# A change to a kernel

A Trainium2 kernel in raw Bass. Each change is traced through the code before it is run; then its result is given, and at the end why.

## The inputs

From the reference program:

~~~python
D_MODEL = 1024
BATCH = 1
SEQ = 512
DEPTH = 2
CTX_LEN = 256
GRID_W = 64
HEAD_DIM = 64
N_HEADS = D_MODEL // HEAD_DIM
CONV_CH = D_MODEL // 2
FOURIER_CH = D_MODEL // 2
FOURIER_GROUP = 64
CONV_WIDTH = 3
WIN_ROWS = 8
WIN_COLS = 16
D_FF = 4 * D_MODEL
N_MOD = 6
EPS = 1e-6
N_META = 16
BLOCK = 128
META_PAD = BLOCK - N_META
ROPE_THETA = 10000.0
NORM_EPS = 1e-6
NEG_INF = -1e30
SWA_HEADS = D_MODEL // (2 * HEAD_DIM)
SWA_KV_HEADS = SWA_HEADS // 4
SWA_GROUP = SWA_HEADS // SWA_KV_HEADS
SWA_WINDOW = 128
SWA_WIDTH = SWA_HEADS * HEAD_DIM
SWA_KV_WIDTH = SWA_KV_HEADS * HEAD_DIM
CONV_CHANNELS = D_MODEL // 2
CONV_WIDTH_2 = 31
CONV_LN_EPS = 1e-5
SB_HEADS = D_MODEL // HEAD_DIM
SB_WIDTH = SB_HEADS * HEAD_DIM
AB_SPLITS = (SWA_WIDTH, SWA_KV_WIDTH, SWA_KV_WIDTH, SWA_WIDTH, 2 * CONV_CHANNELS, CONV_CHANNELS)
AB_IN = sum(AB_SPLITS)
AB_MIX = SWA_WIDTH + CONV_CHANNELS
SB_SPLITS = (SB_WIDTH, SB_WIDTH, SB_WIDTH, SB_WIDTH)
SB_IN = sum(SB_SPLITS)
def setup_inputs(seed=0):
    out = dict(first_inputs(seed))
    for name, value in second_inputs(seed + 1).items():
        if name != "x":
            out[name + "_2"] = value
    return out
def setup_inputs(seed=0):
    import zlib
    import numpy as np
    out = dict(_drawn_inputs(seed))
    spreads = {}
    factors = {'norm_mix_g': 3.977,
     'norm_mlp_g': 17.908,
     'na_q_g': 200.0,
     'na_k_g': 200.0,
     'na_rpb': 200.0,
     'ab_sinks_2': 200.0,
     'ab_conv_ln_b_2': 200.0,
     'meta_tokens_2': 5.068,
     'ab_pre_norm_2': 40.083,
     'ab_conv_b_2': 64.0,
     'ab_conv_ln_g_2': 64.0,
     'ab_post_norm_2': 64.0,
     'sb_pre_norm_2': 56.862,
     'sb_post_norm_2': 64.0,
     'ctx': 6.788,
     'c_ctx': 6.223,
     'na_w_qkv': 5.338,
     'na_w_out': 5.375}
    for name, (base, spread) in spreads.items():
        noise = np.random.default_rng([zlib.crc32(name.encode()), seed]).standard_normal(out[name].shape)
        drawn = base * np.exp(spread * noise) if base else spread * noise
        out[name] = __import__('jax').numpy.asarray(drawn.astype(out[name].dtype))
    for name, factor in factors.items():
        out[name] = (out[name] * factor).astype(out[name].dtype)
    return out
~~~

## The kernel

This version passes the check below. Parts that the changes do not touch are left out, as marked.

~~~python
from contextlib import ExitStack
import numpy as np
import concourse.bass as bass
from concourse import mybir
F32 = mybir.dt.float32
F32R = mybir.dt.float32r
ALU = mybir.AluOpType
ACT = mybir.ActivationFunctionType
AX_X = mybir.AxisListType.X
P = 128
D = 1024
KT_D = D // P
NX = 512
NC = 256
NM = 16
N1 = NX + NC
N2 = NX + NM
HD = 64
# ... lines 19 to 21 left out
D_FF = 4 * D
CHUNKS = D_FF // 512
HALF = D // 2
TAPS = 31
# ... lines 26 to 30 left out
SW = 776
# ... lines 32 to 39 left out
def ada_tiles():
    first = [(("in1", i), 0) for i, n in IN1_ADA.items() for _ in range(n)] + [(("out1", m), 0) for m in range(4) for _ in range(2)]
# ... lines 42 to 54 left out
def _order():
# ... lines 56 to 59 left out
    for layer in range(2):
# ... lines 61 to 71 left out
    def down(layer, c):
        for i in range(4):
            t(("down", layer, c, i))
    for layer in range(2):
# ... lines 76 to 107 left out
TILE = {key: i for i, key in enumerate(TILES)}
# ... lines 109 to 115 left out
def _groups():
    g = GROUPS.append
    def norm(r):
# ... lines 119 to 152 left out
    def down(layer, c):
# ... lines 154 to 203 left out
GROUP = {key: i for i, key in enumerate(GROUPS)}
# ... lines 205 to 208 left out
NH = (NX + NM) // 2
# ... lines 210 to 217 left out
def conv_plan():
    plan, done, spare = [[] for _ in range(26)], [0] * 4, 0.0
    for i in range(26):
        ready = [j for j in range(4) if i >= 2 * j + 2 and done[j] < TAPS]
        spare += 5.83 - 1.2 - 0.75 * (i < 8 and i % 2 or 9 <= i < 14) - 0.9 * (9 <= i < 14) if 2 <= i < 22 else 0
        n = 10 ** 6 if i == 25 else 4 if i >= 22 else int(spare / 0.77)
        while n > 0 and ready:
# ... lines 225 to 230 left out
            ready = [j for j in ready if done[j] < TAPS]
    return plan
CONV_PLAN = conv_plan()
VEC = {}
def _vec():
    at = 0
# ... lines 237 to 243 left out
CON = {}
def _con():
    at = 0
# ... lines 247 to 257 left out
def build(nc, stream, xT, ctxT, metaT, vecs, consts, d64, ropes, rpb, out):
    with ExitStack() as ctx:
        def sb(name, shape, dt=F32, scope=ctx):
            return scope.enter_context(nc.sbuf_tensor(name, shape, dt))
        def sem(name):
            return ctx.enter_context(nc.semaphore(name))
        def sems(name, n):
            return [sem(f"{name}{i}") for i in range(n)]
        XT = sb("XT", [P, KT_D, N1])
# ... lines 267 to 269 left out
        S = sb("S", [P, 4 * SW])
# ... lines 271 to 278 left out
        S0, S1, S2, S3 = (S[:, i * SW:(i + 1) * SW] for i in range(4))
        def v(name, j=None, n=1):
            at, width = VEC[name]
            return vec[:, at:at + width] if j is None else vec[:, at + j:at + j + n]
        def c_(name):
            at, width = CON[name]
            return con[:, at:at + width]
        with ExitStack() as s:
# ... lines 287 to 296 left out
            GH1 = sb("GH1", [P, KT_D, N1], F32R, s)
# ... lines 298 to 300 left out
            GL1 = sb("GL1", [P, KT_D, N1], F32R, s)
# ... lines 302 to 342 left out
        with ExitStack() as s:
            HH4 = sb("HH4", [P, KT_D, N2], F32R, s)
            HL4 = sb("HL4", [P, KT_D, N2], F32R, s)
            QR = sb("QR", [P, 4, N2], F32, s)
            KR = sb("KR", [P, 2, N2], F32, s)
# ... lines 348 to 352 left out
            SGA = sb("SGA", [P, 4, N2], F32, s)
            SGB = sb("SGB", [P, 4, N2], F32, s)
# ... lines 355 to 380 left out
        ps = ctx.enter_context(nc.psum_tensor("ps", [P, 8, 512], F32))
        def pair(g):
            q, kind = g % 4, GROUPS[g][0]
            flat = ps[:, 2 * q:2 * q + 2, :].rearrange("p b n -> p (b n)")
            half2 = kind in ("in3", "rot", "out3", "k4")
            return flat[:, 512 - N2 // 2:512 + N2 // 2] if half2 else flat
# ... lines 387 to 425 left out
        def sem(name):
            return ctx.enter_context(nc.semaphore(name))
# ... lines 428 to 445 left out
        ps_free = sems("ps_free", 4)
# ... lines 447 to 454 left out
        cond_zero = sem("cond_zero")
        cond_mul = sem("cond_mul")
# ... lines 457 to 462 stand in the diff
        h_ready = sem("h_ready")
        zpad_set = sem("zpad_set")
# ... lines 465 to 529 left out
        y_sq = sem("y_sq")
        y_sq_used = sem("y_sq_used")
        post_rstd = sem("post_rstd")
# ... lines 533 to 539 left out
        def turn(index, q=None, step=0):
            return index // 4 if q is None else index // 4 + (step // 4) * q
        def tile_turn(n, q=None, step=0):
            return turn(n - ADA_ALL, q, step)
        NORM_N = [N1, N1, N1, NX, N2, N2]
        NORM_H = [(HH1, HL1), (HH1, HL1), (HH2, HL2), (HH3, HL3), (HH4, HL4), (HH5, HL5)]
        NORM_G = ["gmix0", "gmlp0", "gmix1", "gmlp1", "pre3", "pre4"]
# ... lines 547 to 552 stand in the diff
            return [(t, min(P, n - t * P)) for t in range((n + P - 1) // P)]
        ROOT, RSTD = small[:, 16:22], small[:, 24:30]
        def wait_x(eng, r, j):
            if r == 0:
                eng.wait_ge(x_in, 16)
                eng.wait_ge(ctx_in, 16)
            elif r == 5:
                eng.wait_ge(x_done, j + 1)
            else:
                eng.wait_ge(ps_free[X_GROUP[r](j) % 4], turn(X_GROUP[r](j)) + 1)
            if r == 4:
                eng.wait_ge(meta_in, 16)
        def mod_col(layer, sec, j, e):
            at = 2 * (KT_D * sec + j) + e
            return mod[layer][:, at:at + 1]
        MLP_N = [N1, NX]
        MLP_H = [(HH1, HL1), (HH3, HL3)]
        MLP_T = [2 * 8, 2 * 8]
        MLP_G = [2 * 14, 2 * 12]
# ... lines 572 to 679 left out
        def _(pool):
# ... lines 681 to 699 left out
            def rotate(i):
                g = GROUP["rot", i]
                pool.wait_ge(ps_full[g % 4], turn(g) + 1)
                t, dst = (S0, S1)[i % 2][:, 0:N2], KR[:, 0, :] if i == 0 else QR[:, i - 1, :]
# ... lines 704 to 717 left out
            for k in range(NS):
# ... lines 719 to 721 left out
                nc.gpsimd.tensor_tensor(p, p, r.broadcast_to([P, 2, 512]), ALU.mult).then_inc(p_norm, 1)
# ... lines 723 to 725 left out
            for i in range(5):
                first, n = n, min(TILE["in3", 12 + i], TILE["in3", 2]) + 1
                split_tiles(first, n)
                rotate(i)
            for k in range(NU):
# ... lines 731 to 739 left out
                nc.gpsimd.tensor_tensor(p, p, r, ALU.mult).then_inc(sw_norm, 1)
            between = (TILE["out3", KT_D - 1] + 4) // 4 * 4
            split_tiles(TILE["out3", 2], between)
# ... lines 743 to 747 left out
        def _(act):
            AHEAD = 3
            def upper(n, q=None, st=0, sg=0):
                slot = n % 4
                act.wait_ge(raw_loaded[slot], 16 * tile_turn(n, q, st) + 16)
                if n >= ADA_ALL + 4:
# ... lines 754 to 758 left out
                    elif kind == "g4" or kind in ("q4", "k4") and i:
                        last = ("g", i) if kind == "g4" else ("q" if kind == "q4" else "k1", i - 1)
                        act.wait_ge(side_full, SIDE_AT[last] + 1)
                    else:
                        g = last_group(n - 4)
                        act.wait_ge(ps_full[g % 4], turn(g, q, sg) + 1)
                nc.scalar.activation(WH[:, slot, :], raw[:, slot, :], ACT.Copy).then_inc(hi_done[slot], 1)
# ... lines 766 to 768 left out
            def full(g, q=None, sg=0):
                act.wait_ge(ps_full[g % 4], turn(g, q, sg) + 1)
            def free(g, q=None, sg=0):
                act.wait_ge(ps_free[g % 4], turn(g, q, sg) + 1)
# ... lines 773 to 776 left out
            def root(g, n):
                full(g)
                for rows, a, b in token_parts(n):
# ... lines 780 to 791 stand in the diff
                for j in range(squared, KT_D):
                    square(r, j)
                root(GROUP["normc", r], n)
                after_squares()
                for j in range(KT_D):
# ... lines 797 to 799 left out
                    t = (S0, S1)[j % 2]
                    if NORM_MOD[r] is None:
                        nc.scalar.activation(hh[:, j, 0:n], t[:, 0:n], ACT.Copy).then_inc(h_hi, 1)
                        continue
                    layer, sec = NORM_MOD[r]
# ... lines 805 to 809 left out
                    nc.scalar.activation(o, i, ACT.Identity, bias=mod_col(layer, sec, j, 0)).then_inc(h_hi, 1)
            for part, (cols, loaded) in enumerate(((slice(0, NX), x_in), (slice(NX, N1), ctx_in))):
                act.wait_ge(loaded, 16)
                for j in range(KT_D):
                    if j >= 3:
                        act.wait_ge(first_sum[part], j - 2)
                    dst = (S0, S1)[j % 2] if j else S2
                    nc.scalar.activation(dst[:, cols], XT[:, j, cols], ACT.Square).then_inc(first_sq[part], 1)
# ... lines 818 to 820 left out
            for i in range(16):
                ahead(TILE["in1", i])
                g = GROUP["in1", i]
                if i < 4:
                    full(g)
                    nc.scalar.activation(FT[:, i, :], pair(g)[:, 0:N1], ACT.Copy).then_inc(ps_free[g % 4], 1)
                elif i % 3 == 1:
# ... lines 828 to 833 left out
                    nc.scalar.activation(S0[:, 0:N1], pair(g)[:, 0:N1], ACT.Copy).then_inc(ps_free[g % 4], 1)
                if i >= 4 and i % 3 == 0:
                    j = (i - 4) // 3
                    act.wait_ge(ay_done, j + 1)
                    nc.scalar.activation(GH1[:, j, :], S3[:, 0:N1], ACT.Copy).then_inc(mix_hi, 1)
            for t in range(6):
                g = GROUP["dft1", t]
                full(g)
                nc.scalar.activation(HH1[:].rearrange("p j n -> p (j n)")[:, t * TW:(t + 1) * TW], pair(g),
                                     ACT.Copy).then_inc(u_hi, 1)
# ... lines 844 to 864 left out
            def mlp_up(layer, c, q):
                n, st, sg = MLP_N[layer], MLP_T[layer], MLP_G[layer]
# ... lines 867 to 989 left out
            for i in range(22):
# ... lines 991 to 1004 left out
                elif i >= 14:
                    full(g)
                    dst = SGA[:, i - 14, :] if i < 18 else SGB[:, i - 18, :]
# ... lines 1008 to 1016 left out
                if i == 14:
# ... lines 1018 to 1021 left out
                    nc.scalar.activation(V3m[:], pair(g)[0:NM, NX + P:NX + 2 * P], ACT.Copy).then_inc(ps_free[g % 4], 1)
# ... lines 1023 to 1040 left out
            def sw_pt(k):
# ... lines 1042 to 1046 left out
                nc.scalar.activation(SW_PT[k % 2][0:q, :, 0:n], ps[0:q, 4:6, 0:n], ACT.Copy).then_inc(sw_ptd, 1)
            def sw_upper(b):
                at = slice(b * P, min(b * P + P, N2))
                act.wait_ge(sw_gated, b + 1)
                nc.scalar.activation(HH4[:, 0:4, at], QR[:, :, at], ACT.Copy).then_inc(sw_ahi, 1)
# ... lines 1052 to 1073 left out
            def post(layer):
                n, y, kind = ((N2, Y3, "out3"), (NX, Y5, "out4"))[layer]
                if layer == 0:
                    act.wait_ge(c_ready, 4)
                    act.wait_ge(mix_ready, 8)
# ... lines 1079 to 1093 stand in the diff
            ahead(TILE["q4", 0])
            ahead(TILE["k4", 0])
            full(GROUP["q4", 0])
            nc.scalar.activation(QS4[:, 0, 0, :], pair(GROUP["q4", 0])[:, 0:NX], ACT.Copy, scale=HD ** -0.5).then_inc(qk_hi, 1)
            full(GROUP["k4", 0])
            nc.scalar.activation(KS4[:, 0, 0, :], pair(GROUP["k4", 0]), ACT.Copy).then_inc(qk_hi, 1)
            for w in range(4):
                ahead(TILE["v4", 2 * w])
                for t in range(5):
                    g = GROUP["v4", w, t]
                    full(g)
                    to, of = V4[:, t, 256 * w:256 * w + 256], pair(g)[:, 0:256]
                    if t < 4:
                        nc.scalar.activation(to, of, ACT.Copy).then_inc(ps_free[g % 4], 1)
                    else:
                        nc.scalar.activation(to, of, ACT.Identity, scale=c_("meta")).then_inc(ps_free[g % 4], 1)
# ... lines 1110 to 1120 left out
            def sb_pt(k):
# ... lines 1122 to 1127 left out
                if b:
                    nc.scalar.activation(pt[:, 0:w + P], ps[:, 4 + e, 0:w + P], ACT.Copy).then_inc(pt_done, 2)
                else:
                    nc.scalar.activation(pt[:, 0:w], ps[:, 4 + e, 0:w], ACT.Copy).then_inc(pt_done, 1)
                    nc.scalar.activation(pt[:, w:w + P], sb_meta(k), ACT.Copy).then_inc(pt_done, 1)
            def sb_out(m):
                act.wait_ge(o_gated, m + 1)
                nc.scalar.activation(OH5[:, m, :], GO4[:], ACT.Copy).then_inc(o_hi, 1)
# ... lines 1136 to 1173 left out
        def _(dve):
            def full(g, q=None, sg=0):
                dve.wait_ge(ps_full[g % 4], turn(g, q, sg) + 1)
            def free(g, q=None, sg=0):
                dve.wait_ge(ps_free[g % 4], turn(g, q, sg) + 1)
# ... lines 1179 to 1186 left out
            def ada_products(n, q=None):
                layer, quad, kk, both, to, step = ada_tile(n)
                count = 16 * (n // 2 + 1)
                dve.wait_ge(tile_in[n % 2], count if q is None else count + 16 * 6 * q)
                for k in (2 * kk, 2 * kk + 1):
                    w = ada_ring(n)[:, 512 * (k % 2):512 * (k % 2) + 512]
                    for x in range(1 + both):
# ... lines 1194 to 1197 left out
                        else:
                            earlier = step - both
                            dve.wait_ge(acc_step, earlier if q is None else earlier + 32 * q)
# ... lines 1201 to 1203 left out
            def products_beside(tile):
                for n in range(ADA_0):
                    if ADA_TILES[n][0] == tile:
                        ada_products(n)
# ... lines 1208 to 1213 left out
            def ada_cols(layer, b, q=None):
                at, width = VEC[f"adab{layer}"]
# ... lines 1216 to 1219 left out
                for h in range(2):
# ... lines 1221 to 1223 left out
                    if layer == 0:
                        to, by = (x.rearrange("p (u x e) -> p x u e", u=2, x=4)[:, 2 * h:2 * h + 2] for x in columns(32 + 16 * b, 0, 16))
# ... lines 1226 to 1229 left out
                    to, by = (x.rearrange("p (x e) -> p x e", x=2) for x in columns(8 * b + 4 * h, 8, 4))
                    nc.vector.tensor_tensor(to, sums[:, :, 0:2], by, ALU.add)
                    to, by = (x.rearrange("p (u x e) -> p x u e", u=2, x=4)[:, 2 * h:2 * h + 2, :, 0] for x in columns(32 + 16 * b, 16, 16))
                    nc.vector.tensor_tensor(to, sums[:, :, 2:4], by, ALU.add).then_inc(ps_free[g % 4], 1)
            def first_rows_out(n):
                g = GROUP["adaf", n // 2]
                dve.wait_ge(ada_rowed, n + 1)
                nc.vector.tensor_scalar(first_rows[:, n, :], pair(g)[:, 512 * (n % 2):512 * (n % 2) + 512], 1.0, None,
                                        ALU.mult).then_inc(ada_copied, 1)
            def first_cols(i):
                g = GROUP["adaf", i]
                full(g)
                at = VEC["adab0"][0]
                to, bias = (x.rearrange("p (h s c) -> p h s c", h=2, s=2)[:, :, i, :] for x in (mod[0][:, 0:32], vec[:, at:at + 32]))
                nc.vector.tensor_tensor(to, pair(g)[:, 0:16].rearrange("p (h c) -> p h c", h=2), bias, ALU.add)\
                  .then_inc(ps_free[g % 4], 1)
                free(g)
                half = slice(8 * i, 8 * i + 8)
# ... lines 1248 to 1259 stand in the diff
                    ins = nc.vector.reciprocal(RSTD[0:rows, a:b], ROOT[0:rows, a:b])
                ins.then_inc(done, 1)
            def norm(r):
                n = NORM_N[r]
                hh, hl = NORM_H[r]
                if r:
                    rstd(GROUP["normc", r], n, rstd_done)
                if NORM_MOD[r] is not None:
                    layer, sec = NORM_MOD[r]
                if r == 0:
                    first_cols(0)
                elif NORM_MOD[r] is not None:
                    free(GROUP["adat", layer, {1: 2, 2: 3, 3: 3}[r], 1])
                    nc.vector.scalar_tensor_tensor(amul[:], mod[layer][:, 16 * (sec + 1):16 * (sec + 2)], 1.0,
                                                   v(NORM_G[r]), ALU.add, ALU.mult).then_inc(amul_done, 1)
# ... lines 1275 to 1293 left out
                for j in range(KT_D):
# ... lines 1295 to 1302 left out
                    if NORM_MOD[r] is None:
                        nc.vector.scalar_tensor_tensor(t[:, 0:n], XT[:, j, 0:n], v(NORM_G[r], j), pair(g)[:, 0:n],
                                                       ALU.mult, ALU.mult).then_inc(tn_done, 1)
                    else:
                        if n > NX:
                            nc.vector.scalar_tensor_tensor(t[:, NX:n], XT[:, j, NX:n], amul[:, 2 * j + 1:2 * j + 2],
                                                           pair(g)[:, NX:n], ALU.mult, ALU.mult)
                        nc.vector.scalar_tensor_tensor(t[:, 0:NX], XT[:, j, 0:NX], amul[:, 2 * j:2 * j + 1],
                                                       pair(g)[:, 0:NX], ALU.mult, ALU.mult).then_inc(tn_done, 1)
                    if r == 0 and j == 2:
                        first_rows_out(2)
                    if j and (r, j) != (0, 4):
                        lower(j - 1)
# ... lines 1316 to 1321 stand in the diff
                    nc.vector.scalar_tensor_tensor(XT[:, m, NX:n], pair(g)[:, NX:n], mod_col(layer, sec, m, 1),
                                                   XT[:, m, NX:n], ALU.mult, ALU.add)
                x, y = XT[:, m, 0:NX], pair(g)[:, 0:NX]
                if order:
                    x, y = grid(x), na_order(y)
                nc.vector.scalar_tensor_tensor(x, y, mod_col(layer, sec, m, 0), x, ALU.mult, ALU.add)\
# ... lines 1328 to 1333 stand in the diff
                        sums_out(0, 3)
                    if kind == "out1" and m == 6:
                        ada_cols(0, 3)
                    if m >= 2:
                        norm_sum(r, m - 1)
                norm_sum(r, KT_D - 1)
            for part, cols in enumerate((slice(0, NX), slice(NX, N1))):
                for j in range(1, KT_D):
# ... lines 1342 to 1344 left out
                    nc.vector.tensor_tensor(S2[:, cols], S2[:, cols], (S0, S1)[j % 2][:, cols], ALU.add).then_inc(first_sum[part], 1)
# ... lines 1346 to 1349 left out
            for at in (0, NX + 1, N1 + 2):
                nc.vector.memset(S1[:, at:at + 1], 0.0).then_inc(zpad_set, 1)
            for i in range(16):
                g = GROUP["in1", i]
                j = (i - 4) // 3
                if i >= 4 and i % 3 == 2:
# ... lines 1356 to 1368 left out
                    for tap in (1, 2):
                        dve.wait_ge(conv_step, 3 * j + tap)
                        nc.vector.scalar_tensor_tensor(S2[:, 0:w], S1[:, 2 - tap:w + 2 - tap], v("conv3", 4 * tap + j),
                                                       S2[:, 0:w], ALU.mult, ALU.add).then_inc(conv_step, 1)
# ... lines 1373 to 1424 left out
            def mlp_up(layer, c, q):
                n = MLP_N[layer]
                hh, hl = hid(layer, c)
                for i in range(4):
# ... lines 1429 to 1432 left out
                    t, s = (S0, S1)[i % 2][:, 0:n], (S2, S3)[i % 2][:, 0:n]
                    nc.vector.tensor_tensor(s, t, t, ALU.mult).then_inc(hid_sq, 1)
# ... lines 1435 to 1438 left out
                    if layer == 0:
                        if c == 0 and i == 0:
                            dve.wait_ge(mod_zero, 1)
                        for j in range(1 + c % 2):
# ... lines 1443 to 1448 stand in the diff
                    if layer == 0 and c % 2 == 0 and m == 3:
# ... lines 1450 to 1457 stand in the diff
                n = NX if i < 8 else N1
                g = GROUP["qksum", i]
                free(g)
# ... lines 1461 to 1463 left out
                dst = (QT1 if i < 8 else KT1)[:, i % 8, 0:n]
                nc.vector.scalar_tensor_tensor(dst, QK_RAW[i % 3][:, 0:n], qg8[:] if i < 8 else v("kg"), S3[:, 0:n],
                                               ALU.mult, ALU.mult).then_inc(qk_done, 1)
# ... lines 1467 to 1485 left out
            def na_scores(k):
# ... lines 1487 to 1491 left out
                nc.vector.tensor_tensor(s, s, NA_MASKED[m % 2][:, :, ::-1, NA_KIND[t], ::-1], ALU.add).then_inc(s_biased, 1)
# ... lines 1493 to 1532 left out
            def rotate(i):
                g = GROUP["rot", i]
                dst = KR[:, 0, :] if i == 0 else QR[:, i - 1, :]
# ... lines 1536 to 1587 left out
            def sw_scores(k):
# ... lines 1589 to 1593 left out
                else:
# ... lines 1595 to 1597 left out
                    nc.vector.tensor_tensor(s, s, mask, ALU.add).then_inc(sw_masked, 1)
# ... lines 1599 to 1605 left out
            def sw_gate(b):
# ... lines 1607 to 1610 left out
                nc.vector.tensor_tensor(QR[:, :, at], o, SGA[:, :, at], ALU.mult).then_inc(sw_gated, 1)
# ... lines 1612 to 1616 left out
            for k in range(NU + 5):
# ... lines 1618 to 1635 left out
                if k == 5:
                    lower_tile(TILE["out3", 1])
# ... lines 1638 to 1642 left out
            sw_lower(3)
            sw_lower(4)
            pw_lower(3)
# ... lines 1646 to 1655 stand in the diff
                def add(m):
                    dve.wait_ge(post_t, KT_D + m + 1)
                    nc.vector.tensor_tensor(XT[:, m, 0:n], XT[:, m, 0:n], y[:, m, 0:n], ALU.add).then_inc(x_done_odd, 1)
                for m in range(KT_D):
                    nc.vector.scalar_tensor_tensor(y[:, m, 0:n], y[:, m, 0:n], v(gain, m), pair(g)[:, 0:n], ALU.mult, ALU.mult)\
                      .then_inc(post_t, 1)
                    if layer == 0 and m >= 3:
                        norm_sum(5, m - 2)
                    if layer == 1 and m >= 2 and m % 2 == 0:
                        add(m - 1)
# ... lines 1666 to 1675 left out
            nc.vector.scalar_tensor_tensor(QS4[:, 0, 1, :], pair(g)[:, 0:NX], HD ** -0.5, QS4[:, 0, 0, :].bitcast(F32),
                                           ALU.mult, ALU.subtract).then_inc(ps_free[g % 4], 1)
# ... lines 1678 to 1683 left out
            def sb_mask(k):
                dve.wait_ge(s_full, NS + k + 1)
                s = sb_scores(k)[:, 0:P]
                nc.vector.tensor_tensor(s, s, c_("sbmask"), ALU.add).then_inc(s_biased, 1)
            def sb_weights(k):
# ... lines 1689 to 1693 left out
                nc.vector.tensor_tensor_scan(SB_CP[:, 1:n + 1], om, om, 1.0, ALU.mult, ALU.bypass).then_inc(sb_scan, 1)
                dve.wait_ge(sb_scan, k + 1)
                a = SB_BETA[k % 4][:, 0:n]
                nc.vector.tensor_tensor(a, a, SB_CP[:, 0:n], ALU.mult).then_inc(p_norm, 1)
            def sb_gate(m):
# ... lines 1699 to 1702 left out
                nc.vector.tensor_tensor(GO4[:], ps[:, 6, :], GS4[:], ALU.mult).then_inc(o_gated, 1)
# ... lines 1704 to 1754 left out
        def _(pe):
            def weights(n, q=None, st=0):
                pe.wait_ge(lo_done[n % 4], tile_turn(n, q, st) + 1)
            def empty(g, q=None, sg=0):
                if g >= 4:
                    pe.wait_ge(ps_free[g % 4], turn(g, q, sg))
            def parts(slot, h):
                return ((WH[:, slot, :], h[0]), (WH[:, slot, :], h[1]), (WL[:, slot, :], h[0]))
            def column_parts(n):
# ... lines 1764 to 1780 stand in the diff
                    weights(tile)
                    empty(g)
                for k in range(KT_D):
                    for x, written, ws in ((h[0], h_hi, (WH, WL)), (h[1], h_ready, (WH,))):
                        between(k, int(x is h[1]))
                        pe.wait_ge(written, KT_D * r + k + 1)
                        for g, tile, n in items:
                            for w in ws:
                                for cols in column_parts(n):
                                    ins = nc.tensor.matmul(pair(g)[:, cols], w[:, tile % 4, k * P:(k + 1) * P], x[:, k, cols],
# ... lines 1791 to 1799 left out
            def token_rstd(gc, g, n, rstd_ready, count, between=lambda: None, summed=lambda t: None):
                empty(gc)
                for t, w in token_tiles(n):
                    summed(t)
                    ins = nc.tensor.matmul(pair(gc)[0:w, t:t + 1], S2[:, t * P:t * P + w], c_("mean")[:, 0:1],
                                           start=True, stop=True)
                ins.then_inc(ps_full[gc % 4], 1)
                between()
                empty(g)
                pe.wait_ge(rstd_ready, count)
                for t, w in token_tiles(n):
                    ins = nc.tensor.matmul(pair(g)[:, t * P:t * P + w], RSTD[0:w, t:t + 1].broadcast_to([w, P]),
# ... lines 1812 to 1819 stand in the diff
            def ada_blocks(o, tiles, half):
                for k in range(4 * half, 4 * half + 4):
                    ins = nc.tensor.matmul(o[32 * (k % 4):32 * (k % 4) + 32], cond[:, k, :],
# ... lines 1823 to 1843 left out
            def ada_sums(layer, b, q=None):
                steps = 32 * (b + 1) + 4 * ADA_0 * layer
                acc = (ada_acc0, ada_acc1)[layer or b == 3]
                for h in range(2):
                    g = GROUP["adas", layer, b, h]
                    empty(g, q, MLP_G[0])
                    pe.wait_ge(acc_step, steps if q is None else steps + 32 * q)
                    for s in range(4):
                        ins = nc.tensor.matmul(pair(g)[32 * s:32 * s + 32, 0:256], c_("first"), acc[:, s, 256 * h:256 * h + 256],
                                               start=True, stop=True)
                    ins.then_inc(ps_full[g % 4], 1)
            def ada_turn(layer, b, q=None):
                for h in range(2):
                    g, rows = GROUP["adat", layer, b, h], GROUP["adas", layer, b, h]
                    empty(g, q, MLP_G[0])
                    pe.wait_ge(ps_free[rows % 4], turn(rows, q, MLP_G[0]) + 1)
# ... lines 1860 to 1908 left out
            for t in range(6):
                g = GROUP["dft1", t]
                empty(g)
                first = 2 * P * (t % 2) + t // 2 if t < 4 else NX + t - 4
# ... lines 1913 to 1925 left out
            for i in range(4):
                tile = TILE["dft", i]
                weights(tile)
                for j in range(4):
                    g = GROUP["dft2", j]
                    n, at, halves = (2 * P, 2 * P * i, (2 * (1 - i), 2 * (1 - i) + 1)) if i < 2 else (P, NX + P * (i - 2), (7 - i,))
                    for h, t in enumerate(halves):
                        for a in range(2):
                            for p, (w, u) in enumerate(parts(tile % 4, U)):
# ... lines 1935 to 1939 left out
                    elif i == 3:
                        ins.then_inc(ps_full[g % 4], 1)
                    elif j == 3:
                        ins.then_inc(dft_used, 1)
# ... lines 1944 to 1950 stand in the diff
                    ada_turn(0, 3)
            norm(1)
            def mlp_up(layer, c, q):
                r = 1 + 2 * layer
                for i in range(4):
                    if c == 0 and i < 2:
                        if i == 0:
                            project_first([(GROUP["up", layer, 0, j], TILE["up", layer, 0, j], MLP_N[layer]) for j in range(2)],
                                        MLP_H[layer], r)
                    else:
                        project(GROUP["up", layer, c, i], TILE["up", layer, c, i], MLP_H[layer], MLP_N[layer],
                                q=q, st=MLP_T[layer], sg=MLP_G[layer])
            def mlp_down(layer, c, q):
                def hidden(k):
                    count = 4 * (CHUNKS * layer + c) + k + 1
                    pe.wait_ge(hid_ready, count if q is None else count + 8 * q)
# ... lines 1967 to 1973 stand in the diff
                        ada_turn(1, c // 2, q)
            mlp_steps(pe, 0, mlp_up, mlp_down)
            norm(2)
            def qk_sum(i):
# ... lines 1978 to 1980 left out
                for x, (sq, written) in enumerate(((SQH, square_hi), (SQL, square_lo))):
# ... lines 1982 to 2023 left out
            def na_pv(k):
# ... lines 2025 to 2030 left out
                for i in range(4):
                    n = (NA_VT[t] + (4, 5))[i]
                    for e in range(2):
                        cols = slice((2 * m + e) * HD, (2 * m + e + 1) * HD)
# ... lines 2035 to 2054 left out
            def sw_item(kind, *at):
                j = SW_AT[(kind, *at)]
                h = at[-1]
                cols = slice(h * NH, h * NH + NH)
# ... lines 2059 to 2066 left out
                for k in range(4):
                    if kind == "pw":
                        first = k * 256 + P * (at[0] % 2)
# ... lines 2070 to 2143 left out
            def sw_pv(k):
# ... lines 2145 to 2148 left out
                if b == 4:
                    for m in range(4):
                        for e in range(2):
                            cols = slice((m // 2) * HD, (m // 2 + 1) * HD)
# ... lines 2153 to 2156 left out
                cols = slice((p // 2) * HD, (p // 2 + 1) * HD)
# ... lines 2158 to 2175 left out
                    sw_item(*item)
            pe.wait_ge(sw_aready, 5)
            pe.wait_ge(mix_ready, 8)
# ... lines 2179 to 2187 stand in the diff
            project_first([(GROUP["q4", 0], TILE["q4", 0], NX), (GROUP["k4", 0], TILE["k4", 0], N2)], H5, 5)
            for w in range(4):
                values("v4", H5, w, N2)
            def sb_side(j, blocks):
# ... lines 2192 to 2196 left out
                cols = {"k0": slice(0, NH), "k1": slice(NH, N2)}.get(kind, slice(0, NX))
# ... lines 2198 to 2239 left out
            def sb_pv(j):
# ... lines 2241 to 2244 left out
                for i in range(5 - b):
                    for e in range(2):
                        cols = slice((2 * m + e) * HD, (2 * m + e + 1) * HD)
# ... lines 2248 to 2265 left out
def shape_constants():
    f = np.float32
    con = {"ident": np.eye(P), "mean": np.full((P, P), 1.0 / D), "lnmean": np.full((P, P), 1.0 / HALF),
# ... lines 2269 to 2271 left out
           "first": np.tile(np.arange(32)[None, :] == 0, (P, 1)).astype(float),
# ... lines 2273 to 2282 left out
    for kind, t in ((0, 0), (1, 1), (2, 3)):
# ... lines 2284 to 2300 left out
    for n, halves, first in ((NX, 2, 0), (NC, 1, 2)):
        t = n - 1 - np.arange(n)
        a = 2 * np.pi * (np.outer(t, t[:n // 2]) % n) / n
        both = np.stack([np.cos(a), -np.sin(a)], 1) * n ** -0.5
# ... lines 2305 to 2309 left out
def kernel(**inputs):
# ... lines 2311 to 2319 left out
        kind, i = key[0], key[-1]
# ... lines 2321 to 2331 left out
        if kind in ("q1", "k1", "v1"):
# ... lines 2333 to 2337 left out
        if kind in ("q4", "k4", "v4", "g4"):
            return columns(a["sb_w_in_2"][0], 8 * "qkvg".index(kind[0]) + i)
        return columns(a[{"out1": "ab_w_out", "out2": "na_w_out", "out3": "ab_w_out_2", "out4": "sb_w_out_2"}[kind]][0], i)
    def col(x):
        return x.reshape(-1, P).T
    def twice(x):
        return np.repeat(col(x), 2, axis=1)
# ... lines 2345 to 2372 left out
~~~

## The check

Each version is built for the chip and then run in the instruction-level simulator with its race detector on. The run must end, and the outputs must be finite and agree with the reference within bounds. A version can fail by a data race, a semaphore race, a deadlock, NaN or inf, wrong values, a read of memory that it has not written, or a refusal by the build. The simulator fills memory that was never written with NaN and refuses most reads of bytes that still belong to an earlier tile.

## Change 1, to the kernel above

~~~diff
--- before.py
+++ after.py
@@ -457,6 +457,10 @@
         amul_done = sem("amul_done")
         sq_done = sem("sq_done")
         sq_used = sem("sq_used")
+        half_full = sem("half_full")
+        half_x = sem("half_x")
+        half_sq = sem("half_sq")
+        half_sum = sem("half_sum")
         rstd_done = sem("rstd_done")
         tn_done = sem("tn_done")
         h_hi = sem("h_hi")
@@ -547,6 +551,9 @@
         NORM_MOD = [(0, 0), (0, 3), (1, 0), (1, 3), None, None]
         X_GROUP = [None, lambda j: GROUP["out1", j], lambda j: GROUP["down", 0, CHUNKS - 1, j],
                    lambda j: GROUP["out2", j], lambda j: GROUP["down", 1, CHUNKS - 1, j], None]
+        CUT = {"out1": NX, "down0": NX, "down1": NX // 2, "out3": N2 // 2, "out4": NX // 2}
+        HALF_AT = {kind: i + 1 for i, kind in enumerate(CUT)}
+        NORM_LAST = {1: "out1", 2: "down0", 4: "down1"}
         def token_parts(n):
             return [(P, 0, n // P)] + ([(n % P, n // P, n // P + 1)] if n % P else [])
         def token_tiles(n):
@@ -780,12 +787,16 @@
                     ins = nc.scalar.activation(ROOT[0:rows, a:b], pair(g)[0:rows, a:b], ACT.Sqrt, bias=c_("eps")[0:rows])
                 ins.then_inc(ps_free[g % 4], 1)
             def square(r, j):
-                n = NORM_N[r]
-                wait_x(act, r, j)
+                n, first = NORM_N[r], 0
+                dst = (S0, S1)[j % 2] if j else S2
                 if j >= 3:
                     act.wait_ge(sq_used, 7 * (r - 1) + j - 2)
-                dst = (S0, S1)[j % 2] if j else S2
-                nc.scalar.activation(dst[:, 0:n], XT[:, j, 0:n], ACT.Square).then_inc(sq_done, 1)
+                if j == KT_D - 1 and r in NORM_LAST:
+                    first = CUT[NORM_LAST[r]]
+                    act.wait_ge(half_x, HALF_AT[NORM_LAST[r]])
+                    nc.scalar.activation(dst[:, 0:first], XT[:, j, 0:first], ACT.Square).then_inc(half_sq, 1)
+                wait_x(act, r, j)
+                nc.scalar.activation(dst[:, first:n], XT[:, j, first:n], ACT.Square).then_inc(sq_done, 1)
             def norm(r, squared=0, after_squares=lambda: None, amid_rows=lambda: None):
                 n = NORM_N[r]
                 hh = NORM_H[r][0]
@@ -1079,15 +1090,21 @@
                 for m in range(KT_D):
                     ahead(TILE[kind, m])
                     g = GROUP[kind, m]
-                    full(g)
-                    nc.scalar.activation(y[:, m, 0:n], pair(g)[:, 0:n], ACT.Copy).then_inc(ps_free[g % 4], 1)
-                    free(g)
+                    first, dst = 0, (S0, S1)[m % 2] if m else S2
                     if m >= 3:
                         act.wait_ge(y_sq_used, 7 * layer + m - 2)
-                    elif m == 0:
+                    if m == KT_D - 1:
+                        first = CUT[kind]
+                        act.wait_ge(half_full, HALF_AT[kind])
+                        nc.scalar.activation(y[:, m, 0:first], pair(g)[:, 0:first], ACT.Copy).then_inc(half_x, 1)
+                        act.wait_ge(half_x, HALF_AT[kind])
+                        nc.scalar.activation(dst[:, 0:first], y[:, m, 0:first], ACT.Square).then_inc(half_sq, 1)
+                    full(g)
+                    nc.scalar.activation(y[:, m, first:n], pair(g)[:, first:n], ACT.Copy).then_inc(ps_free[g % 4], 1)
+                    free(g)
+                    if m == 0:
                         act.wait_ge(sw_aready if layer == 0 else o_ready, 5 if layer == 0 else 8 + 8)
-                    nc.scalar.activation(((S0, S1)[m % 2] if m else S2)[:, 0:n], y[:, m, 0:n], ACT.Square)\
-                      .then_inc(y_sq, 1)
+                    nc.scalar.activation(dst[:, first:n], y[:, m, first:n], ACT.Square).then_inc(y_sq, 1)
                 root(GROUP["postc", layer], n)
             post(0)
             norm(5)
@@ -1248,12 +1265,23 @@
                 nc.vector.scalar_tensor_tensor(amul[:, half], mod[0][:, 16:32][:, half], 1.0, v("gmix0")[:, half],
                                                ALU.add, ALU.mult).then_inc(amul_done, 1)
                 dve.wait_ge(amul_done, i + 1)
-            def norm_sum(r, j):
+            def norm_sum(r, j, first=0):
                 n = NORM_N[r]
                 dve.wait_ge(sq_done, KT_D * (r - 1) + j + 1)
                 if j >= 2:
                     dve.wait_ge(sq_used, 7 * (r - 1) + j - 1)
-                nc.vector.tensor_tensor(S2[:, 0:n], S2[:, 0:n], (S0, S1)[j % 2][:, 0:n], ALU.add).then_inc(sq_used, 1)
+                nc.vector.tensor_tensor(S2[:, first:n], S2[:, first:n], (S0, S1)[j % 2][:, first:n], ALU.add)\
+                  .then_inc(sq_used, 1)
+            def half_norm_sum(r):
+                to = slice(0, CUT[NORM_LAST[r]])
+                dve.wait_ge(half_sq, HALF_AT[NORM_LAST[r]])
+                dve.wait_ge(sq_used, 7 * (r - 1) + KT_D - 2)
+                nc.vector.tensor_tensor(S2[:, to], S2[:, to], S1[:, to], ALU.add).then_inc(half_sum, 1)
+            def half_x_update(g, kind, layer, sec):
+                to = slice(0, CUT[kind])
+                dve.wait_ge(half_full, HALF_AT[kind])
+                nc.vector.scalar_tensor_tensor(XT[:, KT_D - 1, to], pair(g)[:, to], mod_col(layer, sec, KT_D - 1, 0),
+                                               XT[:, KT_D - 1, to], ALU.mult, ALU.add).then_inc(half_x, 1)
             def rstd(g, n, done):
                 free(g)
                 for rows, a, b in token_parts(n):
@@ -1316,6 +1344,10 @@
                 lower(KT_D - 1)
                 dve.wait_ge(h_ready, KT_D * r + KT_D)
                 nc.vector.sem_inc(ps_free[g % 4], 1)
+            def rest_x_update(g, m, layer, sec, first, n):
+                full(g)
+                nc.vector.scalar_tensor_tensor(XT[:, m, first:n], pair(g)[:, first:n], mod_col(layer, sec, m, int(first == NX)),
+                                               XT[:, m, first:n], ALU.mult, ALU.add).then_inc(ps_free[g % 4], 1)
             def x_update(g, m, layer, sec, n, q=None, sg=0, order=False):
                 full(g, q, sg)
                 if n > NX:
@@ -1328,6 +1360,15 @@
                   .then_inc(ps_free[g % 4], 1)
             def mixer_out(kind, layer, r, n, order=False):
                 for m in range(KT_D):
+                    if kind in CUT and m == KT_D - 1:
+                        g = GROUP[kind, m]
+                        norm_sum(r, m - 1)
+                        half_x_update(g, kind, layer, 2)
+                        half_norm_sum(r)
+                        rest_x_update(g, m, layer, 2, CUT[kind], n)
+                        products_beside((kind, m))
+                        norm_sum(r, m, CUT[kind])
+                        return
                     x_update(GROUP[kind, m], m, layer, 2, n, order=order)
                     products_beside((kind, m))
                     if kind == "out1" and m == 5:
@@ -1443,6 +1484,14 @@
                             ada_products(chunk_ada(c) + (1 + c % 2) * i + j, q)
             def mlp_down(layer, c, q):
                 for m in range(KT_D):
+                    if (c, m) == (CHUNKS - 1, KT_D - 1):
+                        g, r, kind = GROUP["down", layer, c, m], 2 + 2 * layer, f"down{layer}"
+                        norm_sum(r, m - 1)
+                        half_x_update(g, kind, layer, 5)
+                        rest_x_update(g, m, layer, 5, CUT[kind], MLP_N[layer])
+                        half_norm_sum(r)
+                        norm_sum(r, m, CUT[kind])
+                        return
                     x_update(GROUP["down", layer, c, m], m, layer, 5, MLP_N[layer], q, MLP_G[layer])
                     if layer == 0 and c % 2 == 0 and m == 1:
                         sums_out(1, c // 2, q)
@@ -1450,8 +1499,6 @@
                         ada_cols(1, c // 2, q)
                     if c == CHUNKS - 1 and m >= 2:
                         norm_sum(2 + 2 * layer, m - 1)
-                if c == CHUNKS - 1:
-                    norm_sum(2 + 2 * layer, KT_D - 1)
             mlp_steps(dve, 0, mlp_up, mlp_down)
             norm(2)
             def qk_norm(i):
@@ -1646,10 +1693,17 @@
             def post(layer):
                 n, y, gain = ((N2, Y3, "post3"), (NX, Y5, "post4"))[layer]
                 for m in range(1, KT_D):
-                    dve.wait_ge(y_sq, KT_D * layer + m + 1)
+                    first = 0
                     if m >= 2:
                         dve.wait_ge(y_sq_used, 7 * layer + m - 1)
-                    nc.vector.tensor_tensor(S2[:, 0:n], S2[:, 0:n], (S0, S1)[m % 2][:, 0:n], ALU.add).then_inc(y_sq_used, 1)
+                    if m == KT_D - 1:
+                        kind = ("out3", "out4")[layer]
+                        first = CUT[kind]
+                        dve.wait_ge(half_sq, HALF_AT[kind])
+                        nc.vector.tensor_tensor(S2[:, 0:first], S2[:, 0:first], S1[:, 0:first], ALU.add).then_inc(half_sum, 1)
+                    dve.wait_ge(y_sq, KT_D * layer + m + 1)
+                    nc.vector.tensor_tensor(S2[:, first:n], S2[:, first:n], (S0, S1)[m % 2][:, first:n], ALU.add)\
+                      .then_inc(y_sq_used, 1)
                 rstd(GROUP["postc", layer], n, post_rstd)
                 g = GROUP["post", layer]
                 full(g)
@@ -1764,17 +1818,20 @@
                 if n == N2:
                     return slice(0, N2 // 2), slice(N2 // 2, N2)
                 return (slice(0, NX), slice(NX, n)) if n > NX else (slice(0, n),)
-            def project(g, tile, h, n, depth=KT_D, width=P, col=0, ready=None, q=None, st=0, sg=0):
+            def project(g, tile, h, n, depth=KT_D, width=P, col=0, ready=None, q=None, st=0, sg=0, cut=None):
                 weights(tile, q, st)
                 empty(g, q, sg)
-                for k in range(depth):
-                    if ready is not None:
-                        ready(k)
-                    for i, (w, x) in enumerate(parts(tile % 4, h)):
-                        lhs = w[:, k * width + col:k * width + col + P]
-                        first, last = k == 0 and i == 0, k == depth - 1 and i == 2
-                        for cols in column_parts(n):
-                            ins = nc.tensor.matmul(pair(g)[:, cols], lhs, x[:, k, cols], start=first, stop=last)
+                for some in [column_parts(n)] if cut is None else [[slice(0, cut)], [slice(cut, n)]]:
+                    for k in range(depth):
+                        if ready is not None:
+                            ready(k)
+                        for i, (w, x) in enumerate(parts(tile % 4, h)):
+                            lhs = w[:, k * width + col:k * width + col + P]
+                            first, last = k == 0 and i == 0, k == depth - 1 and i == 2
+                            for cols in some:
+                                ins = nc.tensor.matmul(pair(g)[:, cols], lhs, x[:, k, cols], start=first, stop=last)
+                    if some[-1].stop == cut:
+                        ins.then_inc(half_full, 1)
                 ins.then_inc(ps_full[g % 4], 1)
             def project_first(items, h, r, between=lambda k, part: None):
                 for g, tile, n in items:
@@ -1812,8 +1869,14 @@
                                            c_("ident")[0:w, 0:w], start=True, stop=True)
                 ins.then_inc(ps_full[g % 4], 1)
             def norm(r):
-                pe.wait_ge(sq_used, 7 * (r - 1) + 7)
-                token_rstd(GROUP["normc", r], GROUP["norm", r], NORM_N[r], rstd_done, r + 1)
+                def summed(t):
+                    if r in NORM_LAST:
+                        if t == 0:
+                            pe.wait_ge(half_sum, HALF_AT[NORM_LAST[r]])
+                        if t != CUT[NORM_LAST[r]] // P:
+                            return
+                    pe.wait_ge(sq_used, 7 * (r - 1) + 7)
+                token_rstd(GROUP["normc", r], GROUP["norm", r], NORM_N[r], rstd_done, r + 1, summed=summed)
             def first_summed(t):
                 if t in (0, NX // P):
                     pe.wait_ge(first_sum[t // (NX // P)], KT_D - 1)
@@ -1944,7 +2007,7 @@
             def mixed(k):
                 pe.wait_ge(mix_ready if k < 4 else dft_ready, k % 4 + 1)
             for m in range(KT_D):
-                project(GROUP["out1", m], TILE["out1", m], (GH1, GL1), N1, ready=mixed if m == 0 else None)
+                project(GROUP["out1", m], TILE["out1", m], (GH1, GL1), N1, ready=mixed if m == 0 else None, cut=CUT["out1"] if m == KT_D - 1 else None)
                 if m == 5:
                     ada_sums(0, 3)
                 if m == 6:
@@ -1967,7 +2030,8 @@
                 for m in range(KT_D):
                     project(GROUP["down", layer, c, m], TILE["down", layer, c, m // 2], hid(layer, c), MLP_N[layer],
                             depth=4, width=256, col=P * (m % 2), ready=hidden if m == 0 else None,
-                            q=q, st=MLP_T[layer], sg=MLP_G[layer])
+                            q=q, st=MLP_T[layer], sg=MLP_G[layer],
+                            cut=CUT[f"down{layer}"] if (c, m) == (CHUNKS - 1, KT_D - 1) else None)
                     if layer == 0 and c % 2 == 0 and m == 1:
                         ada_sums(1, c // 2, q)
                     if layer == 0 and c % 2 == 0 and m == 3:
@@ -2179,9 +2243,13 @@
             def post(layer):
                 n, kind, h = ((N2, "out3", H4), (NX, "out4", (OH5, OL5)))[layer]
                 for m in range(KT_D):
-                    project(GROUP[kind, m], TILE[kind, m], h, n)
-                pe.wait_ge(y_sq_used, 7 * layer + 7)
-                token_rstd(GROUP["postc", layer], GROUP["post", layer], n, post_rstd, layer + 1)
+                    project(GROUP[kind, m], TILE[kind, m], h, n, cut=CUT[kind] if m == KT_D - 1 else None)
+                def summed(t):
+                    if t == 0:
+                        pe.wait_ge(half_sum, HALF_AT[kind])
+                    if t == CUT[kind] // P:
+                        pe.wait_ge(y_sq_used, 7 * layer + 7)
+                token_rstd(GROUP["postc", layer], GROUP["post", layer], n, post_rstd, layer + 1, summed=summed)
             post(0)
             norm(5)
             H5 = (HH5, HL5)
~~~

### Trace

1. Hunks in order.
- New semaphores half_full, half_x, half_sq, half_sum.
- CUT: out1 512, down0 512, down1 256, out3 264, out4 256. HALF_AT gives 1 to 5 in that order. NORM_LAST maps r = 1, 2, 4.
- ACT `square`: j = 7 squares XT[:, 7] into S1 in two column parts.
- ACT `post`: m = 7 copies pair(g) to y and squares in two parts.
- DVE: `norm_sum(first)`, `half_norm_sum`, `half_x_update`, `rest_x_update` on S1, S2, XT[:, 7], pair(g).
- DVE `mixer_out` and `mlp_down`: new last trip; the trailing `norm_sum` of `mlp_down` is removed.
- DVE `post`: the m = 7 sum is split.
- PE `project(cut)`: two column groups in turn, half_full after the first.
- PE `norm` and `post`: waits moved into `summed(t)`; `cut` passed for out1, down, out3, out4.

2. Banks. `pair(g)` takes banks 2q and 2q+1 of `ps` [P, 8, 512] fp32. `flat` columns 0:512 are bank 2q, 512:1024 are bank 2q+1. For half2 kinds, `flat[:, 512 - N2 // 2:512 + N2 // 2]` is flat 248:776.
- out1, cut 512, n 768: part one 0:512 is bank 2q, part two 512:768 is bank 2q+1.
- down0: MLP_N[0] = 768, cut 512, the same split over two banks.
- out3: in half2; 0:264 is flat 248:512 (bank 2q), 264:528 is flat 512:776 (bank 2q+1).
- down1: kind "down" is not in half2, MLP_N[1] = 512, cut 256: 0:256 and 256:512 both lie in bank 2q.
- out4: not in half2, n = NX = 512, cut 256: both parts in bank 2q.

3. Is the down1 half read kept apart from the second matmul group? For g = GROUP["down", 1, 7, 7], PE issues depth 4 × 3 parts = 12 matmuls to columns 0:256, then `ins.then_inc(half_full, 1)` brings half_full to 3. The second pass calls `ready` only if m == 0, so at m = 7 no wait stands between the passes: 12 matmuls to 256:512 follow directly. DVE runs `dve.wait_ge(half_full, HALF_AT[kind])` and then reads `pair(g)[:, 0:256]` on all 128 partitions. The wait that would cover the second group, `full(g)`, comes only afterwards in `rest_x_update`. PE waits on neither half_x nor half_sum before those matmuls. The Trainium skill, page "PSUM — Partial Sum Buffer", states that a TensorE write and a VectorE or ScalarE read in one bank and quadrant collide even at disjoint columns, and that guarding must go by bank, not by address. The read and the 12 writes share bank 2q in all four quadrants, and no semaphore orders them on any schedule: a PSUM bank conflict.

4. out4 shows the same shape. PE issues 8 × 3 = 24 matmuls to 0:256, half_full reaches 5, and 24 more go to 256:512. ACT does `act.wait_ge(half_full, HALF_AT[kind])` and copies `pair(g)[:, 0:first]` from bank 2q before `full(g)`. This is a second unordered pair, later in the program.

5. Accumulation flags. The second group's `start=first` at k = 0, i = 0 clears the written-bits of the whole bank in down1 and out4. By the same skill page only bits are cleared, not data, and matmuls complete in program order, so the first group has finished accumulating. Values in 0:256 survive; this adds no wrong result.

6. Counts of the four new semaphores. Order of events: out1, down0, (out2 has no cut), down1, out3, out4.
- half_full: one PE increment each, 1 to 5. With `cut=None`, `some[-1].stop == cut` is false.
- half_x: DVE gives 1, 2, 3; ACT `post` gives 4, 5. Increment 4 follows ACT's own wait for 3 in `square(4, 7)`, so the count is ordered.
- half_sq: ACT only; `square` at r = 1, 2, 4 gives 1, 2, 3, `post` gives 4, 5.
- half_sum: DVE only, 1 to 5.
The waits use fixed HALF_AT values with no q term. `mlp_steps` is left out, so whether c = 7 lies outside any device loop is not shown; the original `if c == CHUNKS - 1` followed by `norm_sum` also carried no q.

7. Deadlock at out1, m = 7? DVE: `norm_sum(1, 6)` needs sq_done ≥ 7, meaning square j = 6, which needs ps_free of out1 group 6 (done at m = 6) and sq_used ≥ 4. Sums j = 1 to 5 were issued at m = 2 to 6, so sq_used reaches 5. `half_x_update` raises half_x to 1. ACT `square(1, 7)` waits sq_used ≥ 5 and half_x ≥ 1, writes S1[:, 0:512], half_sq = 1. `half_norm_sum` waits half_sq ≥ 1 and sq_used ≥ 6, met by `norm_sum(1, 6)`. `rest_x_update` frees g, ACT passes `wait_x`, sq_done = 8, `norm_sum(1, 7, 512)` makes sq_used 7. The chain has no cycle, provided ACT reaches square 7 without other DVE work; the callers of `square` are partly left out.

8. S1 and S2 ordering. S1 at j = 7 was last read by sum j = 5, covered by `sq_used ≥ 7*(r-1) + 5`. The half sum on S2[:, 0:cut] follows sum 6 through the sq_used ≥ 6 wait; the rest sum touches disjoint columns. In ACT `post` the moved wait `y_sq_used ≥ 7*layer + 5` precedes the half square, and `act.wait_ge(half_x, ...)` orders the copy before the square on the same engine. In DVE `post`, `y_sq_used ≥ 7*layer + 6` precedes both parts. These hazards are closed by the quoted waits.

9. ps_free now comes from the rest instruction alone. Does it cover the half read? For out1, `half_norm_sum` waits on half_sq, which follows half_x, before the rest is issued. For down0 and down1 the rest follows directly on DVE's FIFO queue, and PE next waits half_sum at t = 0 of `token_rstd`, which follows half_x. Reuse of the pair comes later in PE's order.

10. PE `summed(t)`. r = 1, 2: t = 0 waits half_sum, t = 512 // 128 = 4 waits sq_used; tiles 0 to 3 read S2[:, 0:512]. r = 4: t = 2 waits sq_used; tiles 0, 1 read 0:256. r = 3, 5 wait at every t. out3: 264 // 128 = 2, tile 2 covers 256:384 and has both waits behind it. out4: t = 2. Each tile is read after its sum.

11. Operands. `int(first == NX)` picks the context column for out1 and down0 (512:768) and column 0 for down1 (256:512), as in `x_update`. For down1 the update covers 0:512 while the square covers 256:528; columns 512:528 come from `meta_in`, waited in `wait_x` for r = 4. Each new DVE instruction has one PSUM input, and each matmul stays in one bank. out1 has `order` false by default; its call is left out.

12. Weighing. Counts, values and deadlock checks close. The splits for out1, down0 and out3 fall on bank edges. The splits for down1 and out4 fall inside one bank, with a read released while PE still writes there. The first to be met is `half_x_update` for down1 against matmuls into columns 256:512; out4 would follow. The forecast is a PSUM bank conflict reported as a data race.

Verdict before the run: it fails with a data race (chance of passing: 10 in 100).

### Result

The version failed with a data race.

~~~text
PsumBankConflict: PSUM bank conflict (core 0): DVE READ(ps) and the earlier PE WRITE(ps) both use PSUM bank 6, partitions 0-31, and nothing orders them: the earlier instruction is PE instruction #8416 and engine DVE is only synchronized with PE instructions through #8404.
Prior Instruction I-14225 :  PE Matmult out=[dt.float32@ps_set+3328:[[4096, 128], [1, 256]]] in=[dt.float32r@GH3_set+3840:[[4096, 128], [1, 256]], dt.float32r@WL_set+3968:[[4096, 128], [1, 128]]] start_tensor_calc=False stop_tensor_calc=True tile_size=(128, 128) tile_position=(0, 0)  update:S[ps_full3]++1
Current Instruction I-5998 : DVE TensorScalarPtr wait:S[half_full]>=3 out=[dt.float32@XT_set+5376:[[6144, 128], [1, 256]]] in=[dt.float32@ps_set+3072:[[4096, 128], [1, 256]], dt.float32@mod1_set+94:[[96, 128], [1, 1]], dt.float32@XT_set+5376:[[6144, 128], [1, 256]]] op0=AluOpType.mult reverse0=False op1=AluOpType.add reverse1=False apply_transpose=False is_tensor_scalar_addr=False is_scalar_tensor_tensor=True is_tensor_tensor_scan=False negate_second_output=False  update:S[half_x]++1
~~~

## Trying a fix

Step 3 found this fault: DVE's `half_x_update` at `half_full` >= 3 reads bank 6 (`ps_set+3072`, 256 columns) against the unordered PE write at `ps_set+3328`; 8416 is 12 matmuls past 8404. Step 4's `out4` repeats it. Giving each half its own bank cures both and keeps PE running.

~~~diff
--- before.py
+++ after.py
@@ -383,4 +383,6 @@
             q, kind = g % 4, GROUPS[g][0]
             flat = ps[:, 2 * q:2 * q + 2, :].rearrange("p b n -> p (b n)")
+            if GROUPS[g] in (("down", 1, CHUNKS - 1, KT_D - 1), ("out4", KT_D - 1)):
+                return flat[:, NX // 2:NX + NX // 2]
             half2 = kind in ("in3", "rot", "out3", "k4")
             return flat[:, 512 - N2 // 2:512 + N2 // 2] if half2 else flat
~~~

For the two last groups, columns 0:256 become flat 256:512 in bank 2q and 256:512 become flat 512:768 in bank 2q+1. Writers and readers all go through `pair(g)`, and no semaphore count moves. The new risk is an earlier direct user of bank 2q+1 in a left-out part; both projections depend on the finished attention outputs, so its order is likely covered. A fault hidden after `down1` is the other risk. Chance of passing: 86 in 100.

The patched version passed the check.

The pass confirms that no conflict is left in the simulator; the patched version was not run on a chip. The patch cures the fault: each half of `down1` and `out4` now has its own bank, with no wait added and no early read given up. That `out4` conflicted before is read from the code, since no run reported it or tested its half of the patch alone. The forecast guessed at left-out users of the second bank, and the pass found none in conflict.

## Why change 1 failed

The rule that decides the case comes from the Trainium skill, page "PSUM — Partial Sum Buffer": two engines that access one bank and quadrant at the same time collide even at disjoint columns. Before the change, the read of this pair in `x_update` stood behind `full(g)`, and so did the copy in ACT `post`. The fault is real on a chip too: by that page, accesses that overlap in time raise `PSUM_COLLISION` and the reader mostly gets wrong data.

The trace in hindsight. One clause is false as written: step 11 gives each new DVE instruction one PSUM input, but the sums in `half_norm_sum` and DVE `post` read only S1 and S2. At most one is what holds, and the verdict does not depend on it. Steps 2 and 3 decided the case and hold. Step 4's `out4` conflict was not reached by the failing run. Steps 6, 7 and 11 rested on left-out lines (`mlp_steps`, the callers of `square`, the `out1` call). The patched version keeps every wait and count of the change and passed, so in the simulator the doubts on counts and deadlock close.

To carry over. When a change splits a matmul output by columns so that another engine reads the first part early, convert the cut to a PSUM bank for each case. If both parts fall in one bank on the same partitions, and no wait orders the early read against the remaining matmuls, the two can collide even though the columns are disjoint.
